# A change to a kernel

A Trainium2 kernel in Tile for eight cores. Each change is traced through the code before it is run; then its result is given, and at the end why.

## The inputs

From the reference program:

~~~python
D_MODEL = 1024
BATCH = 1
SEQ = 512
DEPTH = 1
N_HEADS = 8
N_KV = 2
GQ = N_HEADS // N_KV
HD = 64
Q_WIDTH = N_HEADS * HD
KV_WIDTH = N_KV * HD
WINDOW = 128
BLK = 128
N_FGROUPS = 4
FG_DIM = 128
F_WIDTH = N_FGROUPS * FG_DIM
N_BUCKETS = 32
MAX_DIST = 128
D_FF = 2816
EPS = 1e-6
NEG = -1e30
IN_WIDTH = Q_WIDTH + 2 * KV_WIDTH + F_WIDTH + 2 * D_MODEL
kernel_name = "hybrid_window_gqa_fnet_gated_macaron"
_drawn_inputs = setup_float32
def setup_float32(seed: int = 0) -> dict:
    key = jax.random.key(0)
    ks = jax.random.split(key, 20)
    f32 = jnp.float32
    def w(k, shape, fan_in):
        return jax.random.normal(k, shape, f32) * (fan_in ** -0.5)
    def gain(k, shape):
        return 1.0 + 0.02 * jax.random.normal(k, shape, f32)
    return {
        "x": jax.random.normal(ks[0], (BATCH, SEQ, D_MODEL), f32),
        "g_ffn1": gain(ks[1], (DEPTH, D_MODEL)),
        "w_up1": w(ks[2], (DEPTH, D_MODEL, 2 * D_FF), D_MODEL),
        "w_down1": w(ks[3], (DEPTH, D_FF, D_MODEL), D_FF),
        "g_mix": gain(ks[4], (DEPTH, D_MODEL)),
        "w_in": w(ks[5], (DEPTH, D_MODEL, IN_WIDTH), D_MODEL),
        "b_gate": 0.01 * jax.random.normal(ks[6], (DEPTH, 2 * D_MODEL), f32),
        "sink": 0.5 * jax.random.normal(ks[7], (DEPTH, N_HEADS), f32),
        "rel_bias": 0.5 * jax.random.normal(ks[8], (N_BUCKETS, N_HEADS), f32),
        "w_branch_a": w(ks[9], (DEPTH, Q_WIDTH, D_MODEL), Q_WIDTH),
        "w_branch_b": w(ks[10], (DEPTH, F_WIDTH, D_MODEL), F_WIDTH),
        "w_out": w(ks[11], (DEPTH, D_MODEL, D_MODEL), D_MODEL),
        "g_ffn2": gain(ks[12], (DEPTH, D_MODEL)),
        "w_up2": w(ks[13], (DEPTH, D_MODEL, 2 * D_FF), D_MODEL),
        "w_down2": w(ks[14], (DEPTH, D_FF, D_MODEL), D_FF),
        "g_final": gain(ks[15], (D_MODEL,)),
    }
def setup_float32(seed=0):
    import zlib
    import numpy as np
    out = dict(_drawn_inputs(seed))
    spreads = {}
    factors = {'g_ffn1': 6.11,
     'g_mix': 7.208,
     'b_gate': 64.0,
     'sink': 8.0,
     'g_ffn2': 7.717,
     'g_final': 8.168}
    for name, (base, spread) in spreads.items():
        noise = np.random.default_rng([zlib.crc32(name.encode()), seed]).standard_normal(out[name].shape)
        drawn = base * np.exp(spread * noise) if base else spread * noise
        out[name] = __import__('jax').numpy.asarray(drawn.astype(out[name].dtype))
    for name, factor in factors.items():
        out[name] = (out[name] * factor).astype(out[name].dtype)
    return out
def setup_inputs():
    return {k: jnp.asarray(v).astype(jnp.bfloat16) for k, v in setup_float32(0).items()}
~~~

## The kernel

This version passes the check below.

~~~python
import numpy as np
import ml_dtypes
import concourse.bass as bass
import concourse.tile as tile
from concourse import mybir
BF = mybir.dt.bfloat16
F32 = mybir.dt.float32
F16 = mybir.dt.float16
I32 = mybir.dt.int32
MAGIC = float(0x5F204000)
RS_R1, RS_B, RS_C0, RS_C3 = 2.0172807434242364, -1.3375883791519332, 1.765450589203098, -0.6877953664671215
ACT = mybir.ActivationFunctionType
ALU = mybir.AluOpType
AX = mybir.AxisListType
ENG = mybir.EngineType
ALL = ("core_a", "core_b", "hbm")
EPS = 1e-6
HID = 352
UPW = 2 * HID
ACTN = {(0, 1), (-1, 0), (-1, 1), (-1, 2), (-1, 3), (0, 2), (0, 3), (1, 0), (1, 1), (1, 2), (1, 3), (2, 1), (2, 2)}
def input_shard_spec():
    return {
        "w_down1": (None, ALL, None),
        "w_down2": (None, ALL, None),
        "w_branch_a": (None, None, ALL),
        "w_branch_b": (None, None, ALL),
        "w_out": (None, ALL, None),
    }
def _constants():
    p = np.arange(128)
    ident = np.eye(128)
    ones = np.full((128, 128), 1.0 / 1024)
    sel = (p[:, None] % 16 == np.arange(16)[None, :]).astype(np.float64)
    ang = 2 * np.pi * np.outer(p, p) / 128
    one = np.ones((128, 64))
    epsr = np.zeros((128, 128))
    epsr[0] = np.float32(EPS).astype(ml_dtypes.bfloat16).astype(np.float64)
    epsr[1] = EPS - epsr[0]
    cst = np.concatenate([ident, ones, 0.5 * sel, epsr, one, np.cos(ang), np.sin(ang), ident[::-1]], axis=1)
    s = np.arange(512)
    k1 = np.arange(257)
    a1 = 2 * np.pi * (np.outer(s, k1) % 512) / 512
    dft = np.concatenate([np.cos(a1), np.sin(a1)], axis=1) / 256.0
    dft = dft.reshape(4, 128, 514).transpose(1, 0, 2).reshape(128, 2056)
    rel = np.arange(512) - 255
    n = np.abs(rel)
    half, max_exact = 16, 8
    n_safe = np.maximum(n, 1).astype(np.float32)
    large = max_exact + (np.log(n_safe / max_exact) / np.log(128 / max_exact) * (half - max_exact)).astype(np.int32)
    large = np.minimum(large, half - 1)
    bucket = (rel > 0).astype(np.int32) * half + np.where(n < max_exact, n, large)
    onehot = np.zeros((33, 512))
    for i in range(512):
        if n[i] <= 128:
            onehot[bucket[i], i] = 1.0
        else:
            onehot[32, i] = -1e30
    bf = lambda a: np.ascontiguousarray(a.astype(np.float32)).astype(ml_dtypes.bfloat16)
    return bf(cst), bf(dft), bf(onehot)
def kernel(tc, ins, outs):
    nc = tc.nc
    out = outs[0]
    cst_np, dft_np, oh_np = _constants()
    cst_d = nc.inline_tensor(cst_np, name="cst_tab")
    dft_d = nc.inline_tensor(dft_np, name="dft_tab")
    oh_d = nc.inline_tensor(oh_np, name="oh_tab")
    sync, act, dve, pe, pool = nc.sync, nc.scalar, nc.vector, nc.tensor, nc.gpsimd
    pid = sync.partition_id()
    from contextlib import ExitStack
    with ExitStack() as es:
        sb = es.enter_context(tc.sbuf_pool(name="sb", bufs=1))
        wk = es.enter_context(tc.sbuf_pool(name="wk", bufs=2))
        dr = es.enter_context(tc.tile_pool(name="dr", bufs=1, space=bass.MemoryType.DRAM))
        psA = es.enter_context(tc.psum_pool(name="psA", bufs=4))
        psD = es.enter_context(tc.psum_pool(name="psD", bufs=2))
        psS = es.enter_context(tc.psum_pool(name="psS", bufs=2))
        def mm_tile():
            return psA.tile([128, 512], F32, name="mm")
        def dn_tile():
            return psD.tile([128, 512], F32, name="dn")
        def sm_tile():
            return psS.tile([128, 512], F32, name="sm")
        xloc = sb.tile([64, 1024], BF, name="xloc")
        cst = sb.tile([128, 464], BF, name="cst")
        trg = sb.tile([128, 384], BF, name="trg")
        ident, ones = cst[:, 0:128], cst[:, 128:256]
        sel50, epsr, one = cst[:, 256:272], cst[0:2, 272:400], cst[0:2, 400:464]
        cosd, sind = trg[:, 0:128], trg[:, 128:256]
        g1b = sb.tile([8, 128], BF, name="g1b")
        gb = sb.tile([24, 128], BF, name="gb")
        gbg = sb.tile([2, 128], BF, name="gbg")
        wu = [sb.tile([128, 8 * UPW], BF, name=f"wu{l}") for l in range(2)]
        wd = [sb.tile([128, 3, 1024], BF, name=f"wd{l}") for l in range(2)]
        wqk = sb.tile([128, 8, 128], BF, name="wqk")
        wvf = sb.tile([128, 8, 128], BF, name="wvf")
        wg = sb.tile([128, 2, 8, 128], BF, name="wg")
        wba = sb.tile([128, 8, 128], BF, name="wba")
        wbb = sb.tile([128, 4, 128], BF, name="wbb")
        wo = sb.tile([128, 1024], BF, name="wo")
        dft = sb.tile([128, 4, 514], BF, name="dft")
        oh = sb.tile([33, 512], BF, name="oh")
        rb = sb.tile([33, 1], BF, name="rb")
        skb = sb.tile([1, 1], BF, name="skb")
        scr = dr.tile([1, 512], BF, name="scr")
        bias = sb.tile([128, 384], BF, name="bias")
        brev = sb.tile([128, 384], BF, name="brev")
        w_in = ins["w_in"][0]
        def UPIECE(l, k, i, gated=False):
            v = wu[l][:].rearrange("p (c f) -> p c f", c=8)
            src = ins["w_up1" if l == 0 else "w_up2"][0].rearrange("(c p) (k f) -> p c k f", p=128, k=2)
            if k == 2:
                if gated:
                    gate(v[0:1, 0, 352:353])
                sync.dma_start(out=v[:, :, 352:384], in_=src[:, :, 1, bass.ds(pid * HID + 320, 32)])
                return
            sl = slice(4 * i, 4 * i + 4)
            o, n = (384, 320) if k else (0, 352)
            if gated:
                gate(v[0:1, 4 * i, o : o + 1])
            sync.dma_start(out=v[:, sl, o : o + n], in_=src[:, sl, k, bass.ds(pid * HID, n)])
        def load_down(l, w):
            sync.dma_start(out=wd[l][:, 0:2, :], in_=w[0, 0:256].rearrange("(c p) f -> p c f", p=128))
            sync.dma_start(out=wd[l][0:96, 2, :], in_=w[0, 256:352])
        def load_in(dst, start, n):
            sync.dma_start(out=dst, in_=w_in[:, bass.ds(start, n)].rearrange("(c p) f -> p c f", p=128))
        def gate(t):
            dve.memset(t, 0.0)
        act.dma_start(out=cst[:], in_=cst_d[:, 0:464])
        act.dma_start(out=g1b[:], in_=ins["g_ffn1"][0].rearrange("(c p) -> c p", p=128))
        xr = ins["x"][0].rearrange("(j r) d -> j r d", j=4)
        sync.dma_start(out=xloc[:], in_=xr[:, bass.ds(pid * 16, 16), :])
        UPIECE(0, 0, 0)
        UPIECE(0, 0, 1)
        UPIECE(0, 1, 0)
        def SMALL():
            for i, g in enumerate(("g_mix", "g_ffn2", "g_final")):
                src = ins[g][0] if len(ins[g].shape) == 2 else ins[g][:]
                sync.dma_start(out=gb[8 * i : 8 * i + 8, :], in_=src.rearrange("(c p) -> c p", p=128))
            bg = ins["b_gate"][0].rearrange("(k r p) -> k r p", k=2, p=128)
            sync.dma_start(out=gbg[:], in_=bg[:, bass.ds(pid, 1), :].rearrange("k r p -> (k r) p"))
            sync.dma_start(out=rb[0:32, :], in_=ins["rel_bias"][:, bass.ds(pid, 1)])
            sync.dma_start(out=skb[:], in_=ins["sink"][:, bass.ds(pid, 1)])
            sync.dma_start(out=oh[:], in_=oh_d[:, :])
        def LOADS1():
            gate(wd[0][0:1, 0, 0:1])
            load_down(0, ins["w_down1"])
            sync.dma_start(out=trg[:], in_=cst_d[:, 464:848])
            sync.dma_start(out=wbb[:], in_=ins["w_branch_b"][0].rearrange("(c p) f -> p c f", p=128))
            SMALL()
            load_in(wqk[:, :, 0:64], pid * 64, 64)
            load_in(wqk[:, :, 64:128], (pid // 4) * 64 + 512, 64)
            load_in(wvf[:, :, 0:64], (pid // 4) * 64 + 640, 64)
            load_in(wvf[:, :, 64:128], pid * 64 + 768, 64)
            for h in range(2):
                sync.dma_start(out=dft[:, 2 * h : 2 * h + 2].rearrange("p c k -> p (c k)"), in_=dft_d[:, 1028 * h : 1028 * h + 1028])
        def GPIECE(k, h):
            gate(wg[0:1, k, 4 * h, 0:1])
            start = pid * 128 + (1280 + 1024 * k)
            src = w_in[:, bass.ds(start, 128)].rearrange("(c p) f -> p c f", p=128)
            sync.dma_start(out=wg[:, k, 4 * h : 4 * h + 4], in_=src[:, 4 * h : 4 * h + 4])
        def APIECE():
            gate(wba[0:1, 0, 0:1])
            for h in range(2):
                sync.dma_start(out=wba[64 * h : 64 * h + 64], in_=ins["w_branch_a"][0].rearrange("(c p) f -> p c f", p=64))
        def OPIECE():
            gate(wo[0:1, 0:1])
            sync.dma_start(out=wo[:], in_=ins["w_out"][0])
        def WPIECE(h):
            w = ins["w_down2"]
            gate(wd[1][0:1, h, 0:1])
            n = 96 if h == 2 else 128
            sync.dma_start(out=wd[1][0:n, h, :], in_=w[0, h * 128 : h * 128 + n])
        hsrc = [[sb.tile([128, 128], F16, name=f"hs{s}{j}") for j in range(4)] for s in range(3)]
        hall = [[sb.tile([128, 8, 8, 16], F16, name=f"ha{s}{j}") for j in range(4)] for s in range(3)]
        rc = [[sb.tile([128, 1024], BF, name=f"rc{s}{j}") for j in range(4)] for s in range(3)]
        rt = sb.tile([128, 257], BF, name="rt")
        rtall = sb.tile([128, 8, 257], BF, name="rtall")
        ot = [sb.tile([128, 128], BF, name=f"ot{n}") for n in range(4)]
        otall = [sb.tile([128, 8, 128], BF, name=f"oa{n}") for n in range(4)]
        yall = [sb.tile([128, 1024], BF, name=f"yall{j}") for j in range(4)]
        shared = [t[:] for s in range(3) for t in hall[s] + rc[s]] + [rtall[:]] + [t[64 * (n % 2) : 64 * (n % 2) + 64] for n, t in enumerate(otall)] + [t[:] for t in yall]
        cc = es.enter_context(tc.collective(replica_groups=[list(range(8))], shared_outs=shared, sems=40))
        semi = iter(cc.sems)
        def gather(dst, src, pat, dst_ap=None):
            s = next(semi)
            dst_ap = dst[:] if dst_ap is None else dst_ap
            n = cc.remote_dma_broadcast_einops(dst_ap, src, remote_sem=s, repeat=pat)
            cc.wait_inc(s, n, acquire=[dst_ap])
        def gatherh(dst, src):
            gather(dst, src[:], "R p f -> S p R f", dst_ap=dst[:].rearrange("p r c q -> p r (c q)"))
        def scatter(dst, src):
            s = next(semi)
            n = cc.remote_dma_broadcast_einops(dst[:], src[:], remote_sem=s, rearrange="R (S q) f -> S (R q) f")
            cc.wait_inc(s, n, acquire=[dst[:]])
        es.enter_context(tc.manual_schedule(engines={ENG.PE, ENG.Activation, ENG.DVE, ENG.Pool, ENG.SP}))
        gT = sb.tile([128, 34], F32, name="gT")
        xT = sb.tile([128, 8, 64], F32, name="xT")
        dve.memset(rb[32:33, :], 1.0)
        warm = sb.tile([128, 512], BF, name="warm")
        dve.memset(warm[:], 0.0)
        zr = sb.tile([128, 32], BF, name="zr")
        zx = sb.tile([64, 32], BF, name="zx")
        ssel = sb.tile([128, 4, 32], F32, name="ssel")
        gfin = sb.tile([128, 256], BF, name="gfin")
        yTs = [sb.tile([128, 8, 32], BF, name=f"yT{j}") for j in range(3)]
        for zt in [zr[:], zx[32:64, :], ssel[:], gfin[:]] + [t[:] for t in yTs]:
            dve.memset(zt, 0.0)
        dum = sb.tile([1, 2], F32, name="dum")
        dve.memset(dum[:], 1.0)
        def rsq(m, n, nm):
            r = wk.tile([128, n], F32, name=nm)
            act.activation(r[:], m, ACT.Abs_reciprocal_sqrt, scale=RS_C3 * RS_C3)
            return r
        def RSQLOAD():
            act.activation(dum[:, 1:2], dum[:, 0:1], ACT.Abs_reciprocal_sqrt)
        def SILULOAD():
            act.activation(dum[:, 1:2], dum[:, 0:1], ACT.Silu)
        def EXPLOAD():
            act.activation(dum[:, 1:2], dum[:, 0:1], ACT.Exp)
        def rsqrt(m, n, nm):
            y = wk.tile([128, n], F32, name=nm + "y")
            t = wk.tile([128, n], F32, name=nm + "t")
            q = wk.tile([128, n], F32, name=nm + "q")
            dve.tensor_scalar(y[:].bitcast(I32), m.bitcast(I32), -0.5, MAGIC, op0=ALU.mult, op1=ALU.add)
            dve.tensor_tensor(t[:], y[:], y[:], op=ALU.mult)
            dve.tensor_tensor(t[:], t[:], m, op=ALU.mult)
            dve.scalar_tensor_tensor(q[:], t[:], RS_B, t[:], op0=ALU.add, op1=ALU.mult)
            dve.scalar_tensor_tensor(y[:], t[:], RS_R1, y[:], op0=ALU.subtract, op1=ALU.mult)
            dve.scalar_tensor_tensor(y[:], q[:], RS_C0, y[:], op0=ALU.add, op1=ALU.mult)
            return y
        def warmup(n, w=512):
            junk = sm_tile()
            for _ in range(n):
                pe.matmul(junk[:, 0:w], lhsT=warm[:, 0:128], rhs=warm[:, 0:w], start=True, stop=True)
        RSQLOAD()
        warmup(6)
        t = sm_tile()
        pe.matmul(t[:, 0:8], lhsT=g1b[:], rhs=ident[0:8, 0:8], start=True, stop=True)
        act.activation(gT[:, 0:8], t[:, 0:8], ACT.Copy, scale=RS_C3)
        x0 = sm_tile()
        for c in range(8):
            pe.matmul(x0[:, c * 16 : c * 16 + 16], lhsT=xloc[0:16, c * 128 : c * 128 + 128], rhs=ident[0:16, 0:16], start=True, stop=True)
        x0v = x0[:, 0:128].rearrange("p (c t) -> p c t", c=8)
        sq00 = sb.tile([128, 8, 16], BF, name="sq00")
        act.activation(sq00[:], x0v, ACT.Square)
        xp = mm_tile()
        for c in range(8):
            pe.matmul(xp[:, c * 64 : c * 64 + 64], lhsT=xloc[:, c * 128 : c * 128 + 128], rhs=ident[0:64, 0:64], start=True, stop=True)
        xpv = xp[:].rearrange("p (c t) -> p c t", c=8)
        ss0 = sm_tile()
        pe.matmul(ss0[:, 0:16], lhsT=epsr, rhs=one[:, 0:16], start=True, stop=False)
        for c in range(8):
            pe.matmul(ss0[:, 0:16], lhsT=ones, rhs=sq00[:, c, :], start=False, stop=(c == 7))
        rs0 = rsq(ss0[:, 0:16], 16, "rn")
        sq0 = sb.tile([128, 8, 64], BF, name="sq0")
        act.activation(sq0[:], xpv, ACT.Square)
        g8 = gT[:, 0:8].unsqueeze(2)
        gx00 = sb.tile([128, 8, 16], F32, name="gx00")
        dve.tensor_tensor(gx00[:], x0v, g8.to_broadcast([128, 8, 16]), op=ALU.mult)
        def hmul(dst, gx, rsb, s, j):
            if (s, j) in ACTN:
                dve.scalar_tensor_tensor(dst, gx, -1.0, rsb, op0=ALU.mult, op1=ALU.mult)
            else:
                dve.tensor_tensor(dst, gx, rsb, op=ALU.mult)
        def hput(j, gx, rs):
            hmul(hsrc[0][j][:].rearrange("p (c q) -> p c q", c=8), gx, rs.unsqueeze(1).to_broadcast([128, 8, 16]), -1, j)
            gatherh(hall[0][j], hsrc[0][j])
        hput(0, gx00[:], rs0[:])
        UPIECE(0, 2, 0, gated=True)
        UPIECE(0, 1, 1, gated=True)
        ssp = sm_tile()
        pe.matmul(ssp[:, 0:64], lhsT=epsr, rhs=one, start=True, stop=False)
        for c in range(8):
            pe.matmul(ssp[:, 0:64], lhsT=ones, rhs=sq0[:, c, :], start=False, stop=(c == 7))
        rsr = rsq(ssp[:, 0:64], 64, "r0")
        act.activation(xT[:], xpv, ACT.Copy)
        SILULOAD()
        gx0 = sb.tile([128, 8, 64], F32, name="gx0")
        dve.tensor_tensor(gx0[:], xpv, g8.to_broadcast([128, 8, 64]), op=ALU.mult)
        warmup(4)
        for j in range(1, 4):
            hput(j, gx0[:, :, 16 * j : 16 * j + 16], rsr[:, 16 * j : 16 * j + 16])
        LOADS1()
        xres = [[xT[:, :, 16 * j : 16 * j + 16] for j in range(4)]]
        for s in range(3):
            xres.append([sb.tile([128, 8, 16], F32, name=f"xr{s}{j}")[:] for j in range(4)])
        hid = {}
        gu = {}
        def UPG(l, j, hs):
            ha = hall[0 if l == 0 else 2][j]
            if 0 in hs:
                gu["t", l, j] = mm_tile()
            t = gu["t", l, j]
            for h in hs:
                for c in range(8):
                    o = c * UPW + h * 128
                    pe.matmul(t[:, h * 128 : h * 128 + 128], lhsT=wu[l][:, o : o + 128], rhs=ha[:, :, c, :], start=(c == 0), stop=(c == 7))
        def UPA(l, j):
            UPG(l, j, (0, 1, 2))
            UPT(l, j)
        def UPT(l, j):
            ha = hall[0 if l == 0 else 2][j]
            w = wu[l]
            t = gu["t", l, j]
            for c in range(8):
                for i in range(2):
                    o = c * UPW + 640
                    pe.matmul(t[64 * i : 64 * i + 64, 384:448], lhsT=w[:, o : o + 64], rhs=ha[:, 4 * i : 4 * i + 4, c, :], start=(c == 0), stop=(c == 7))
            a = wk.tile([128, 448], F32, name="ag")
            hd = wk.tile([128, 3, 128], BF, name="hd")
            act.activation(a[:, 0:256], t[:, 0:256], ACT.Silu)
            act.activation(a[96:128, 320:448], t[64:96, 256:384], ACT.Silu)
            for i in range(2):
                act.activation(a[64 * i : 64 * i + 64, 256:320], t[0:64, 256 + 64 * i : 320 + 64 * i], ACT.Silu)
            dve.tensor_tensor(hd[64:96, 2, :], a[96:128, 320:448], t[96:128, 256:384], op=ALU.mult)
            for i in range(2):
                p = slice(64 * i, 64 * i + 64)
                dve.tensor_tensor(hd[0:64, 2, p], a[p, 256:320], t[p, 384:448], op=ALU.mult)
            gu[l, j] = a
            hid[l, j] = hd
        def UPB(l, j):
            ha = hall[0 if l == 0 else 2][j]
            u = mm_tile()
            for h in range(2):
                for c in range(8):
                    o = c * UPW + 384 + h * 128
                    pe.matmul(u[:, h * 128 : h * 128 + 128], lhsT=wu[l][:, o : o + 128], rhs=ha[:, :, c, :], start=(c == 0), stop=(c == 7))
            dve.tensor_tensor(hid[l, j][:, 0:2].rearrange("p h t -> p (h t)"), gu[l, j][:, 0:256], u[:, 0:256], op=ALU.mult)
        def evac_rs(s, j, tiles):
            pd = wk.tile([128, 1024], BF, name="pd")
            if s == 1 and j == 1:
                act.activation(pd[:, 0:512], tiles[0][:], ACT.Copy)
            else:
                dve.tensor_copy(pd[:, 0:512], tiles[0][:])
            act.activation(pd[:, 512:1024], tiles[1][:], ACT.Copy)
            scatter(rc[s][j], pd)
        def DOWN(l, j):
            hd = hid[l, j]
            tiles = []
            for half in range(2):
                t = dn_tile()
                for h in range(3):
                    k = 96 if h == 2 else 128
                    pe.matmul(t[:], lhsT=hd[0:k, h, :], rhs=wd[l][0:k, h, half * 512 : half * 512 + 512], start=(h == 0), stop=(h == 2))
                tiles.append(t)
            evac_rs(0 if l == 0 else 2, j, tiles)
        st = {}
        def SUM(s, j):
            t = sm_tile()
            for c in range(8):
                pe.matmul(t[:, c * 16 : c * 16 + 16], lhsT=rc[s][j][:, c * 128 : c * 128 + 128], rhs=sel50, start=True, stop=True)
            x1 = xres[s + 1][j]
            dve.tensor_tensor(x1, t[:, 0:128].rearrange("p (c q) -> p c q", c=8), xres[s][j], op=ALU.add)
            sq = wk.tile([128, 128], BF, name="sq")
            act.activation(sq[:].rearrange("p (c q) -> p c q", c=8), x1, ACT.Square)
            gx = wk.tile([128, 8, 16], F32, name="gx")
            gcol = gT[:, 8 * (s + 1) : 8 * (s + 1) + 8]
            dve.tensor_tensor(gx[:], x1, gcol.unsqueeze(2).to_broadcast([128, 8, 16]), op=ALU.mult)
            st[s, j] = (sq, gx)
        def NORMA(s, j):
            sq, gx = st[s, j]
            t = sm_tile()
            pe.matmul(t[:, 0:16], lhsT=epsr, rhs=one[:, 0:16], start=True, stop=False)
            for c in range(8):
                pe.matmul(t[:, 0:16], lhsT=ones, rhs=sq[:, c * 16 : c * 16 + 16], start=False, stop=(c == 7))
            st["r", s, j] = (rsq if (s, j) in ACTN else rsqrt)(t[:, 0:16], 16, "rn")
        def NORMB(s, j):
            rs, gx = st["r", s, j], st[s, j][1]
            rsb = rs[:].unsqueeze(1).to_broadcast([128, 8, 16])
            if s < 2:
                hmul(hsrc[s + 1][j][:].rearrange("p (c q) -> p c q", c=8), gx[:], rsb, s, j)
                gatherh(hall[s + 1][j], hsrc[s + 1][j])
            else:
                yT = yTs[j]
                hmul(yT[:, :, 0:16], gx[:], rsb, s, j)
                st["y", j] = yT
        def NORM(s, j):
            NORMA(s, j)
            NORMB(s, j)
        def TOKTAB():
            dve.tensor_copy(zr[:, 0:16], sel50)
            dve.tensor_copy(zx[32:64, 0:16], ident[32:64, 48:64])
            gf = ins["g_final"][:]
            for g in range(4):
                dve.tensor_scalar(ssel[:, g, 0:16], sel50, 1.0 / 512, None, op0=ALU.mult)
                sync.dma_start(out=gfin[32 * g : 32 * g + 16, :], in_=bass.AP(gf.tensor, gf.offset + 256 * g, [[0, 16], [1, 256]]))
        def DOWNL(l=1):
            hd = hid[l, 3]
            pd = wk.tile([128, 1024], BF, name="pd")
            for a, n, t in ((0, 512, dn_tile()), (512, 256, dn_tile()), (768, 256, mm_tile())):
                for h in range(3):
                    k = 96 if h == 2 else 128
                    pe.matmul(t[:, 0:n], lhsT=hd[0:k, h, :], rhs=wd[l][0:k, h, a : a + n], start=(h == 0), stop=(h == 2))
                if a == 512:
                    act.activation(pd[:, a : a + n], t[:, 0:n], ACT.Copy)
                else:
                    dve.tensor_copy(pd[:, a : a + n], t[:, 0:n])
                if a != 512:
                    sl = slice(0, 512) if a == 0 else slice(512, 1024)
                    scatter(rc[2 * l][3][:, sl], pd[:, sl])
        def TOK(k):
            if k == 0:
                at["tok"] = mm_tile()
            t = at["tok"]
            src, z, r = (xloc, zx, slice(32, 64)) if k == 0 else (rc[k - 1][3], zr, slice(0, 128))
            for g in range(4):
                pe.matmul(t[32 * g : 32 * g + 32, 0:256], lhsT=z[r], rhs=src[r, 256 * g : 256 * g + 256], start=(k == 0), stop=(k == 3))
        def put(j, y):
            sm, n = next(semi), 0
            for g in range(4):
                n += cc.remote_dma_broadcast_einops(yall[j][:, 256 * g : 256 * g + 256], y[32 * g : 32 * g + 16, :], remote_sem=sm, repeat="R q f -> S (R q) f")
            cc.wait_inc(sm, n, acquire=[yall[j][:]])
            sync.dma_start(out=out[0, 128 * j : 128 * j + 128, :], in_=yall[j][:])
        def TOKN():
            t = at["tok"][:, 0:256]
            jk = sb.tile([128, 256], BF, name="tokj")
            ssq = sb.tile([128, 1], F32, name="tokss")
            act.activation(jk[:], t, ACT.Square, accum_out=ssq[:])
            m = sm_tile()
            pe.matmul(m[:, 0:1], lhsT=epsr, rhs=one[:, 0:1], start=True, stop=False)
            pe.matmul(m[:, 0:1], lhsT=ssel[:].rearrange("p g q -> p (g q)"), rhs=ssq[:], start=False, stop=True)
            ri = sb.tile([128, 1], F32, name="tokri")
            act.activation(ri[:], m[:, 0:1], ACT.Abs_reciprocal_sqrt)
            y = sb.tile([128, 256], BF, name="toky")
            dve.scalar_tensor_tensor(y[:], t, ri[:], gfin[:], op0=ALU.mult, op1=ALU.mult)
            put(3, y)
        def FIN(j):
            yT = st["y", j]
            yq = wk.tile([128, 256], BF, name="yq")
            t = dn_tile()
            for i in range(2):
                for g in range(4):
                    pe.matmul(t[32 * g : 32 * g + 32, 128 * i : 128 * i + 128], lhsT=yT[:, 2 * g + i, :], rhs=ident, start=True, stop=True)
            dve.tensor_copy(yq[:], t[:, 0:256])
            put(j, yq)
        qT = sb.tile([64, 512], F16, name="qT")
        kT = sb.tile([64, 512], F16, name="kT")
        vf = sb.tile([128, 4, 128], BF, name="vf")
        at = {}
        ga = sb.tile([128, 2, 512], F32, name="ga")
        def ev(e, dst, src, scale=1.0):
            if e == "a":
                act.activation(dst, src, ACT.Copy, scale=scale)
            elif scale == 1.0:
                dve.tensor_copy(dst, src)
            else:
                dve.tensor_scalar(dst, src, scale, None, op0=ALU.mult)
        def zmm(j, w):
            ha = hall[1][j]
            t = mm_tile()
            for c in range(8):
                pe.matmul(t[:, 0:128], lhsT=w[:, c, :], rhs=ha[:, :, c, :], start=(c == 0), stop=(c == 7))
            return t
        def ZQ(j, e="d"):
            t = zmm(j, wqk)
            sl = slice(128 * j, 128 * j + 128)
            ev(e, kT[:, sl], t[64:128, 0:128])
            ev(e, qT[:, sl], t[0:64, 0:128], 0.125)
        def ZF(j, e="a"):
            t = zmm(j, wvf)
            vt = wk.tile([128, 128], BF, name="vft")
            ev(e, vt[:], t[:, 0:128])
            at["vt", j] = vt
        def ZV(j, e="a"):
            t = sm_tile()
            pe.matmul(t[:, 0:128], lhsT=at["vt", j][:], rhs=ident, start=True, stop=True)
            ev(e, vf[:, j, :], t[:, 0:128])
        def ZG(j, k, raw=False):
            t = zmm(j, wg[:, k])
            dst = ga[:, k, 128 * j : 128 * j + 128]
            if raw:
                dve.tensor_copy(dst, t[:, 0:128])
            else:
                act.activation(dst, t[:, 0:128], ACT.Tanh, bias=gT[:, 32 + k : 33 + k], scale=0.5)
        def ZT(j, ks=(0, 1)):
            for k in ks:
                dst = ga[:, k, 128 * j : 128 * j + 128]
                act.activation(dst, dst, ACT.Tanh, bias=gT[:, 32 + k : 33 + k], scale=0.5)
        scs = [sb.tile([128, 385], F32, name=f"sc{n}") for n in range(4)]
        pps = [sb.tile([128, 385], BF, name=f"pp{n}") for n in range(4)]
        dgs = [sb.tile([128, 128], BF, name=f"dg{n}") for n in range(4)]
        pts = [sb.tile([128, 384], BF, name=f"pt{n}") for n in range(4)]
        dens = sb.tile([128, 4], F32, name="dens")
        def rng(n):
            lo, hi = max(n - 1, 0), min(n + 2, 4)
            return lo, hi, (hi - lo) * 128, (lo - (n - 1)) * 128
        def SCA(n):
            lo, hi, w, b0 = rng(n)
            t = mm_tile()
            pe.matmul(t[:, 0:w], lhsT=qT[:, n * 128 : n * 128 + 128], rhs=kT[:, lo * 128 : hi * 128], start=True, stop=True)
            sc = scs[n]
            mx = sb.tile([128, 1], F32, name=f"mx{n}")
            dve.tensor_tensor_reduce(sc[:, 1 : 1 + w], t[:, 0:w], bias[:, b0 : b0 + w], scale=1.0, scalar=sc[:, 0:1], op0=ALU.add, op1=ALU.max, accum_out=mx[:])
            nm = sb.tile([128, 1], F32, name=f"nm{n}")
            dve.tensor_scalar(nm[:], mx[:], -1.0, None, op0=ALU.mult)
            at["nm", n] = nm
        def SCB(n):
            lo, hi, w, b0 = rng(n)
            act.activation(pps[n][:, 0 : 1 + w], scs[n][:, 0 : 1 + w], ACT.Exp, bias=at["nm", n][:], accum_out=dens[:, n : n + 1])
        def SC2(n):
            rd = wk.tile([128, 1], F32, name="rd")
            dve.reciprocal(rd[:], dens[:, n : n + 1])
            dve.tensor_scalar(dgs[n][:], ident, rd[:], None, op0=ALU.mult)
        def PVT(n, e="a"):
            lo, hi, w, b0 = rng(n)
            t = mm_tile()
            for i in range(hi - lo):
                pe.matmul(t[:, i * 128 : i * 128 + 128], lhsT=pps[n][:, 1 + i * 128 : 129 + i * 128], rhs=dgs[n][:], start=True, stop=True)
            ev(e, pts[n][:, 0:w], t[:, 0:w])
        def PVM(n):
            lo, hi, w, b0 = rng(n)
            t = sm_tile()
            p = slice(64 * (n % 2), 64 * (n % 2) + 64)
            for i in range(hi - lo):
                pe.matmul(t[p, 0:128], lhsT=vf[:, lo + i, 0:64], rhs=pts[n][:, i * 128 : i * 128 + 128], start=(i == 0), stop=(i == hi - lo - 1))
            dve.tensor_copy(ot[n][p], t[p, 0:128])
            gather(otall[n], ot[n][p], "R d t -> S d R t", dst_ap=otall[n][p])
        one1 = sb.tile([1, 128], BF, name="one1")
        dve.memset(one1[:], 1.0)
        def TABLES():
            t = sm_tile()
            pe.matmul(t[:, 0:24], lhsT=gb[0:24, :], rhs=ident[0:24, 0:24], start=True, stop=True)
            pe.matmul(t[:, 24:26], lhsT=gbg[:], rhs=ident[0:2, 0:2], start=True, stop=True)
            pe.matmul(t[:, 26:27], lhsT=one1[:], rhs=skb[:], start=True, stop=True)
            b = mm_tile()
            pe.matmul(b[0:1, :], lhsT=rb[:], rhs=oh[:], start=True, stop=True)
            dve.tensor_scalar(gT[:, 8:32], t[:, 0:24], RS_C3, None, op0=ALU.mult)
            dve.tensor_scalar(gT[:, 32:34], t[:, 24:26], 0.5, None, op0=ALU.mult)
            for n in range(4):
                dve.tensor_copy(scs[n][:, 0:1], t[:, 26:27])
            bt = sb.tile([1, 512], BF, name="bt")
            act.activation(bt[:], b[0:1, :], ACT.Copy)
            sync.dma_start(out=scr[:], in_=bt[:])
            flat = scr[:].rearrange("a b -> (a b)")
            toep = bass.AP(flat.tensor, flat.offset, [[1, 128], [1, 384]])
            sync.dma_start(out=brev[:], in_=toep)
        def BIAS():
            t = mm_tile()
            pe.matmul(t[:, 0:384], lhsT=trg[:, 256:384], rhs=brev[:], start=True, stop=True)
            act.activation(bias[:], t[:, 0:384], ACT.Copy)
        wcs = sb.tile([128, 8, 128], BF, name="wcs")
        wcn = sb.tile([128, 8, 128], BF, name="wcn")
        sgn = sb.tile([128, 1], F32, name="sgn")
        pool.memset(sgn[0:64], 1.0)
        pool.memset(sgn[64:128], -1.0)
        def WFOLD():
            for h in range(2):
                t = mm_tile()
                for r in range(4):
                    for k, m in ((0, cosd), (1, sind)):
                        pe.matmul(
                            t[64 * k : 64 * k + 64, r * 128 : r * 128 + 128],
                            lhsT=m[:, (r % 2) * 64 : (r % 2) * 64 + 64],
                            rhs=wbb[:, 2 * h + r // 2, :],
                            start=True,
                            stop=True,
                        )
                act.activation(wcs[:, 4 * h : 4 * h + 4].rearrange("p g f -> p (g f)"), t[:], ACT.Copy)
            pool.tensor_scalar(wcn[:], wcs[:], sgn[:, 0:1], None, op0=ALU.mult)
        def RD(j):
            if j == 0:
                at["rd"] = dn_tile()
            t = at["rd"]
            for h in range(2):
                pe.matmul(t[64 * h : 64 * h + 64, 0:257], lhsT=vf[:, j, 64:128], rhs=dft[:, j, 257 * h : 257 * h + 257], start=(j == 0), stop=(j == 3))
            if j == 3:
                dve.tensor_copy(rt[:], t[:, 0:257])
                gather(rtall, rt[:], "R d t -> S d R t")
        def YB(h):
            t = at["yb", h] = mm_tile()
            w = wcs if h else wcn
            for r in range(8):
                pe.matmul(t[:, 0:256], lhsT=w[:, r, :], rhs=rtall[:, r, h : 256 + h], start=(r == 0), stop=(r == 7))
        def YM(h):
            sl = slice(256 * h, 256 * h + 256)
            t = at["yb", h]
            y = t[:, 255::-1] if h else t[:, 0:256]
            dve.scalar_tensor_tensor(m2[:, sl], ga[:, 1, sl], 1.0, y, op0=ALU.add, op1=ALU.mult)
        m2 = sb.tile([128, 512], BF, name="m2")
        m1 = sb.tile([128, 512], BF, name="m1")
        mx = sb.tile([128, 512], BF, name="mx")
        def BA(h):
            tt = [dn_tile(), dn_tile()]
            for q in range(8):
                for i in range(2):
                    p = slice(64 * i, 64 * i + 64)
                    pe.matmul(tt[i][:, 0:128], lhsT=wba[p, q, :], rhs=otall[2 * h + i][p, q, :], start=(q == 0), stop=(q == 7))
            for i in range(2):
                sl = slice(256 * h + 128 * i, 256 * h + 128 * i + 128)
                dve.scalar_tensor_tensor(m1[:, sl], ga[:, 0, sl], 1.0, tt[i][:, 0:128], op0=ALU.add, op1=ALU.mult)
                dve.tensor_tensor(mx[:, sl], m1[:, sl], m2[:, sl], op=ALU.add)
        def WO(j):
            tiles = []
            for half in range(2):
                t = mm_tile()
                pe.matmul(t[:], lhsT=mx[:, 128 * j : 128 * j + 128], rhs=wo[:, half * 512 : half * 512 + 512], start=True, stop=True)
                tiles.append(t)
            evac_rs(1, j, tiles)
        def W(n=1):
            junk = dn_tile()
            for _ in range(n):
                pe.matmul(junk[:, 0:512], lhsT=warm[:, 0:128], rhs=warm[:, 0:512], start=True, stop=True)
        UPA(0, 0)
        UPB(0, 0)
        UPA(0, 1)
        UPB(0, 1)
        DOWN(0, 0)
        UPA(0, 2)
        WFOLD()
        GPIECE(0, 0)
        GPIECE(0, 1)
        UPIECE(1, 0, 0, True)
        TABLES()
        UPB(0, 2)
        SUM(0, 0)
        DOWN(0, 1)
        NORM(0, 0)
        GPIECE(1, 0)
        UPA(0, 3)
        GPIECE(1, 1)
        UPIECE(1, 0, 1, True)
        DOWN(0, 2)
        SUM(0, 1)
        UPB(0, 3)
        RSQLOAD()
        NORM(0, 1)
        BIAS()
        DOWNL(0)
        ZQ(0)
        SUM(0, 2)
        ZF(0)
        ZG(0, 0, True)
        NORMA(0, 2)
        NORMB(0, 2)
        SUM(0, 3)
        ZQ(1)
        ZF(1)
        NORMA(0, 3)
        EXPLOAD()
        NORMB(0, 3)
        APIECE()
        OPIECE()
        UPIECE(1, 1, 0, True)
        UPIECE(1, 1, 1, True)
        UPIECE(1, 2, 0, True)
        SCA(0)
        SCB(0)
        ZV(0)
        ZQ(2)
        ZF(2)
        ZV(1)
        SCA(1)
        SCB(1)
        ZQ(3)
        SC2(0)
        ZF(3)
        ZV(2)
        SC2(1)
        SCA(2)
        SCA(3)
        ZG(1, 0)
        ZV(3)
        SCB(2)
        SCB(3)
        RD(0)
        RD(1)
        RD(2)
        RD(3)
        PVT(0)
        PVT(1)
        SC2(2)
        SC2(3)
        ZG(0, 1)
        PVT(2, "d")
        PVM(0)
        PVT(3)
        PVM(1)
        ZG(1, 1)
        PVM(3)
        PVM(2)
        WPIECE(0)
        WPIECE(1)
        WPIECE(2)
        ZT(0, (0, ))
        ZG(2, 0)
        ZG(2, 1)
        ZG(3, 0)
        ZG(3, 1)
        YB(0)
        YM(0)
        BA(0)
        RSQLOAD()
        YB(1)
        WO(0)
        YM(1)
        BA(1)
        WO(1)
        WO(2)
        WO(3)
        W(2)
        SUM(1, 0)
        W(1)
        SUM(1, 1)
        NORM(1, 0)
        W(1)
        SUM(1, 2)
        NORM(1, 1)
        W(1)
        SUM(1, 3)
        NORM(1, 2)
        UPG(1, 0, (0, 1))
        NORM(1, 3)
        SILULOAD()
        UPG(1, 0, (2, ))
        UPT(1, 0)
        UPB(1, 0)
        UPA(1, 1)
        UPB(1, 1)
        TOKTAB()
        DOWN(1, 0)
        UPA(1, 2)
        UPB(1, 2)
        SUM(2, 0)
        DOWN(1, 1)
        NORM(2, 0)
        UPA(1, 3)
        RSQLOAD()
        FIN(0)
        SUM(2, 1)
        UPB(1, 3)
        NORMA(2, 1)
        DOWN(1, 2)
        NORMB(2, 1)
        DOWNL()
        FIN(1)
        TOK(0)
        SUM(2, 2)
        TOK(1)
        NORMA(2, 2)
        TOK(2)
        NORMB(2, 2)
        TOK(3)
        FIN(2)
        TOKN()
~~~

## The check

Each version is built for the chip and then run in the instruction-level simulator with its race detector on. The run must end, and the outputs must be finite and agree with the reference within bounds. A version can fail by a data race, a semaphore race, a deadlock, NaN or inf, wrong values, a read of memory that it has not written, or a refusal by the build. The simulator fills memory that was never written with NaN and refuses most reads of bytes that still belong to an earlier tile. Tile gives a tile its slot at its first write; tiles of one tag take their slots in the order in which the code first writes them, while other ready work may be reordered; a deadlock over slots is found when the kernel is built.

## Change 1, to the kernel above

~~~diff
--- before.py
+++ after.py
@@ -17,7 +17,7 @@
 EPS = 1e-6
 HID = 352
 UPW = 2 * HID
-ACTN = {(0, 1), (-1, 0), (-1, 1), (-1, 2), (-1, 3), (0, 2), (0, 3), (1, 0), (1, 1), (1, 2), (1, 3), (2, 1), (2, 2)}
+ACTN = {(0, 1), (-1, 0), (-1, 1), (-1, 2), (-1, 3), (0, 2), (0, 3), (2, 1), (2, 2)}
 def input_shard_spec():
     return {
         "w_down1": (None, ALL, None),
@@ -539,10 +539,6 @@
             pe.matmul(t[:, 0:384], lhsT=trg[:, 256:384], rhs=brev[:], start=True, stop=True)
             act.activation(bias[:], t[:, 0:384], ACT.Copy)
         wcs = sb.tile([128, 8, 128], BF, name="wcs")
-        wcn = sb.tile([128, 8, 128], BF, name="wcn")
-        sgn = sb.tile([128, 1], F32, name="sgn")
-        pool.memset(sgn[0:64], 1.0)
-        pool.memset(sgn[64:128], -1.0)
         def WFOLD():
             for h in range(2):
                 t = mm_tile()
@@ -556,7 +552,6 @@
                             stop=True,
                         )
                 act.activation(wcs[:, 4 * h : 4 * h + 4].rearrange("p g f -> p (g f)"), t[:], ACT.Copy)
-            pool.tensor_scalar(wcn[:], wcs[:], sgn[:, 0:1], None, op0=ALU.mult)
         def RD(j):
             if j == 0:
                 at["rd"] = dn_tile()
@@ -566,16 +561,24 @@
             if j == 3:
                 dve.tensor_copy(rt[:], t[:, 0:257])
                 gather(rtall, rt[:], "R d t -> S d R t")
-        def YB(h):
-            t = at["yb", h] = mm_tile()
-            w = wcs if h else wcn
+        yq = sb.tile([128, 257], F32, name="yqs")
+        def YB():
+            ty = [mm_tile(), mm_tile()]
             for r in range(8):
-                pe.matmul(t[:, 0:256], lhsT=w[:, r, :], rhs=rtall[:, r, h : 256 + h], start=(r == 0), stop=(r == 7))
+                for h in range(2):
+                    p = slice(64 * h, 64 * h + 64)
+                    pe.matmul(ty[h][:, 0:257], lhsT=wcs[p, r, :], rhs=rtall[p, r, :], start=(r == 0), stop=(r == 7))
+            act.activation(yq[:], ty[1][:, 0:257], ACT.Copy)
+            at["yb"] = ty[0]
         def YM(h):
             sl = slice(256 * h, 256 * h + 256)
-            t = at["yb", h]
-            y = t[:, 255::-1] if h else t[:, 0:256]
-            dve.scalar_tensor_tensor(m2[:, sl], ga[:, 1, sl], 1.0, y, op0=ALU.add, op1=ALU.mult)
+            t = at["yb"]
+            yb = sb.tile([128, 256], F32, name=f"yb{h}")
+            if h:
+                dve.tensor_tensor(yb[:], t[:, 256:0:-1], yq[:, 256:0:-1], op=ALU.add)
+            else:
+                dve.tensor_tensor(yb[:], t[:, 0:256], yq[:, 0:256], op=ALU.subtract)
+            dve.scalar_tensor_tensor(m2[:, sl], ga[:, 1, sl], 1.0, yb[:], op0=ALU.add, op1=ALU.mult)
         m2 = sb.tile([128, 512], BF, name="m2")
         m1 = sb.tile([128, 512], BF, name="m1")
         mx = sb.tile([128, 512], BF, name="mx")
@@ -585,6 +588,9 @@
                 for i in range(2):
                     p = slice(64 * i, 64 * i + 64)
                     pe.matmul(tt[i][:, 0:128], lhsT=wba[p, q, :], rhs=otall[2 * h + i][p, q, :], start=(q == 0), stop=(q == 7))
+            at["ba", h] = tt
+        def BM(h):
+            tt = at["ba", h]
             for i in range(2):
                 sl = slice(256 * h + 128 * i, 256 * h + 128 * i + 128)
                 dve.scalar_tensor_tensor(m1[:, sl], ga[:, 0, sl], 1.0, tt[i][:, 0:128], op0=ALU.add, op1=ALU.mult)
@@ -678,42 +684,40 @@
         ZG(1, 1)
         PVM(3)
         PVM(2)
+        ZT(0, (0, ))
+        YB()
+        BA(0)
+        YM(0)
+        BM(0)
+        ZG(2, 0)
+        WO(0)
+        ZG(2, 1)
+        WO(1)
+        ZG(3, 0)
+        YM(1)
+        ZG(3, 1)
+        SILULOAD()
+        BA(1)
+        BM(1)
+        SUM(1, 0)
+        WO(2)
+        WO(3)
+        NORM(1, 0)
+        W(2)
+        SUM(1, 1)
+        NORM(1, 1)
+        W(2)
         WPIECE(0)
         WPIECE(1)
         WPIECE(2)
-        ZT(0, (0, ))
-        ZG(2, 0)
-        ZG(2, 1)
-        ZG(3, 0)
-        ZG(3, 1)
-        YB(0)
-        YM(0)
-        BA(0)
-        RSQLOAD()
-        YB(1)
-        WO(0)
-        YM(1)
-        BA(1)
-        WO(1)
-        WO(2)
-        WO(3)
-        W(2)
-        SUM(1, 0)
-        W(1)
-        SUM(1, 1)
-        NORM(1, 0)
-        W(1)
+        UPA(1, 0)
         SUM(1, 2)
-        NORM(1, 1)
-        W(1)
+        NORMA(1, 2)
+        UPB(1, 0)
+        NORMB(1, 2)
         SUM(1, 3)
-        NORM(1, 2)
-        UPG(1, 0, (0, 1))
-        NORM(1, 3)
-        SILULOAD()
-        UPG(1, 0, (2, ))
-        UPT(1, 0)
-        UPB(1, 0)
+        NORMA(1, 3)
+        NORMB(1, 3)
         UPA(1, 1)
         UPB(1, 1)
         TOKTAB()
~~~

### Trace

1. The diff, hunk by hunk.
 - `ACTN` loses (1, 0) to (1, 3): norms of stage 1 go from `rsq` on ScalarE to `rsqrt` on VectorE, and `hmul` loses its -1 there.
 - `wcn`, `sgn`, two `pool.memset` and the `pool.tensor_scalar` in `WFOLD` go away.
 - `YB()` now fills two `mm` tiles of 257 columns, from partitions 0:64 and 64:128 of `wcs` and `rtall`; the new `yq` ("yqs", 128x257 F32) gets a copy of the second.
 - `YM(h)` builds a new `yb{h}` (128x256 F32) from PSUM and `yq`, then writes `m2`.
 - `BA` is split into `BA` (matmuls, two `dn` tiles) and `BM` (VectorE).
 - The call list is reordered from `ZT(0, (0, ))` to `UPB(1, 1)`; `WPIECE` calls move later, one `RSQLOAD` goes, and `SILULOAD` moves earlier.

2. Does the norm keep its sign? `NORMA` picks `rsqrt` and `hmul` picks the plain multiply by the same set `ACTN`, with the same key (1, j). `gT[:, 8:32]` carries `RS_C3`, which is negative. `rsq` gives 1/(|RS_C3| sqrt m), hence its -1; `rsqrt` has the constant built into its polynomial and is paired with the plain multiply for (0, 0) and (2, 0). Both selectors switch together, so the sign closes. `rsqrt` takes one PSUM operand, `m`, with SBUF others: the one-PSUM-input rule for VectorE in the Trainium skill's page "PSUM — Partial Sum Buffer" holds.

3. Are removed names still read? `wcn` and `sgn` were read only by the old `YB` and `WFOLD`. No other read remains.

4. Is the new FNet algebra the old one? Before, columns 0:256 took `wcn` (rows 64:128 negated): cosine part minus sine part. Now `ty[0]` holds rows 0:64 (cosine) and `ty[1]` rows 64:128 (sine), and `h = 0` subtracts. For `h = 1`, old `t` index m held column m + 1, read from 255 down to 0: columns 256 to 1. New `256:0:-1` gives 256 down to 1, 256 elements, and adds. They agree.

5. Are the new matmuls legal? Trips r = 0, h = 0 and h = 1: lhsT and rhs both start at partition 0, then both at 64; 257 F32 columns take 1028 bytes, inside one bank. Could different row tiles meet in one bank? `ty[0]` and `ty[1]` are two live tiles, each its own bank, so the warned collision does not arise. Each bank has one group, start at r = 0, stop at r = 7. This closes. VectorE then reads one PSUM input and one SBUF input, also legal.

6. Names: the `yq` inside `FIN` is local, with tag "yq" against "yqs". `yb0` and `yb1` are each made once. SBUF growth is about 1 KiB net, too small to matter.

7. Who writes `ga` before each read in the new order? Under `manual_schedule` each engine follows the code. `YM(0)` reads `ga[:, 1, 0:256]`, written by `ZG(0, 1)` and `ZG(1, 1)`, both above. `BM(0)` reads `ga[:, 0, 0:256]`: `ZG(0, 0, True)` finished by `ZT(0, (0, ))`, and `ZG(1, 0)`. Both close.

8. `YM(1)` reads `ga[:, 1, sl]` with `sl = slice(256, 512)`. Its writers are `ZG(2, 1)` for columns 256:384 and `ZG(3, 1)` for 384:512. The new list is `ZG(3, 0)`, `YM(1)`, `ZG(3, 1)`. So the last 128 columns of the second plane have no writer before the read. Could anything else have written them? `ga` has a single allocation; the writes are only in `ZG` and `ZT`, and `ZT` runs only as `ZT(0, (0, ))`. No memset covers it. Could Tile reorder? The dependency recorded between `YM(1)` and the later `ZG(3, 1)` is a write after a read, which keeps the read first. The read is therefore of never-written bytes.

9. What follows: the bytes are NaN in the simulator, (NaN + 1) * y goes to `m2[:, 384:512]`, then through `BM(1)` into `mx` and `WO(3)`, so every core would scatter NaN for block 3.

10. Does a slot cycle come earlier? `ty[0]` stays live until `YM(1)`. After it come `ty[1]`, `ZG(2, 0)`, two of `WO(0)`, `ZG(2, 1)`, two of `WO(1)` and `ZG(3, 0)`. With a free pool, three slots remain: `ty[1]` is freed by the ScalarE copy, `ZG(2, 0)` by its tanh, `WO(0)` by its two copies; none of these waits on `YM(1)`. With strict rotation, the second `WO(0)` tile would need the slot of `ty[0]`, whose release needs `YM(1)`, which needs `ZG(2, 1)`, later on TensorE: a cycle. Slots are taken from a free pool, so the cycle is not expected, though it stays a smaller possibility.

11. Remaining places. `dn`: `BA(0)` tiles are freed by `BM(0)` before `BA(1)`. `BM(1)` reads `ga[:, 0, 256:512]`, written by `ZG(2, 0)` and `ZG(3, 0)`. `WPIECE` still precedes `DOWN(1, 0)`. `SUM(1, 0)` follows the scatter of `WO(0)`, and `UPA(1, 0)` follows the gather in `NORM(1, 0)`. The order is the same on every core, with no semaphore added. These close.

12. Weighing: the read in step 8 is certain on every schedule; the slot cycle in step 10 depends on a rotation that is not indicated. The forecast is a read of `ga[:, 1, 384:512]` before its first write, which would then show as NaN.

Verdict before the run: it reads memory that it has not written, or goes out of bounds (chance of passing: 3 in 100).

### Result

The version read memory that it had not written, or went out of bounds.

~~~text
concourse.bass_interp.WorkerFailure: Worker process crashed during simulation: 1 (exit code 1), 2 (exit code 1), 5 (exit code 1), 6 (exit code 1), 7 (exit code 1), 8 (exit code 1)
Worker 1 raised RuntimeError: Attempt to read data for sbuf tensor ga_335 (id: 109) accessed memory that's partially uninitialized
(The other workers' errors are in this exception's `raised`, and on stderr.)
~~~

## Trying a fix

Step 8 found this fault: `ga_335` (id: 109) in worker 1's message is `ga`, and the partially uninitialized part is `ga[:, 1, 384:512]`. The change put `YM(1)` ahead of its writer, `ZG(3, 1)`. Exchanging the two calls supplies the missing columns; `BM(1)` has its writers already.

~~~diff
--- before.py
+++ after.py
@@ -695,6 +695,6 @@
         WO(1)
         ZG(3, 0)
+        ZG(3, 1)
         YM(1)
-        ZG(3, 1)
         SILULOAD()
         BA(1)
~~~

`YM(1)` now follows all writers of its 256 columns. `ty[0]` stays live over one more `mm` tile, that of `ZG(3, 1)`, which its own tanh frees; three slots remain for it. The failing version was built and reached simulation, so the slot cycle of step 10 did not occur. A hidden fault could remain in the reordered stage 1 norms or the `wd[1]` loads, yet their writers all precede their readers. A pass is likely. Chance of passing: 90 in 100.

The patched version passed the check.

The run confirms that the order of these two calls was the fault, and that nothing it hid fails the check; the patched version was not run on a chip. The patch cures the fault. It gives up only the place of `YM(1)` ahead of the last gate tile's matmuls and tanh. `YM(1)` could also stand lower, anywhere above `BM(1)`, the first reader of `m2[:, 256:512]`.

## Why change 1 failed

The rule comes from the code and the check: dependencies follow the written order, so the later tanh is held behind the read as a write after a read, and no wait can make the value appear earlier. In the kernel before the change, all four calls `ZG(2, 0)` to `ZG(3, 1)` stood before `YB(0)`, which protected the read. By the code a chip would multiply stale SBUF contents into `m2` (not run).

The trace in hindsight. Step 8 decided it, with the right columns and the right later writer. One claim about the consequence is false: step 12 says the read "would then show as NaN", and step 9 says "every core would scatter NaN". The simulator refused the read itself, so no NaN reached `WO(3)`. The growth in step 6 recounts to 3076 bytes added and 2052 removed, 1024 net, as stated. Step 10 left a slot cycle open on a guess about rotation. The failing version already got through the build into simulation, and the patched version, which keeps `ty[0]` live over one more `mm` tile, passed, so that doubt is settled.

To carry over. When calls that fill slices of one buffer are interleaved with their consumers, set each consumer's full column range against the writers above it in the code; here `YM(1)` spans two blocks and needs both `ZG(2, 1)` and `ZG(3, 1)` first.
